# A change to a kernel

A Trainium2 kernel in Tile. Each change is traced through the code before it is run; then its result is given, and at the end why.

## The inputs

From the reference program:

~~~python
D_MODEL = 1024
BATCH = 1
SEQ = 1024
DEPTH = 1
DEC_BATCH = 8
DEC_SEQ = 4
PAST_LEN = 8192
PAGE_SIZE = 128
N_META = 16
D_MIX = 2 * D_MODEL
D_CONV_GRP = D_MODEL
D_SSM = D_MIX - D_CONV_GRP
SSM_HEAD_DIM = 64
SSM_HEADS = D_SSM // SSM_HEAD_DIM
SSM_GROUPS = 2
SSM_STATE = 128
SSM_CONV = 4
CHUNK = 128
CONF_KERNEL = 31
FFN_KERNEL = 3
D_FF = 2816
GN = SSM_GROUPS * SSM_STATE
XBC_DIM = D_SSM + 2 * GN
OFF_Z = 2 * D_CONV_GRP
OFF_XBC = OFF_Z + D_SSM
OFF_DT = OFF_XBC + XBC_DIM
IN_PROJ_DIM = OFF_DT + SSM_HEADS
EPS = 1e-5
kernel_name = "hymba_conformer_ssd_convffn_step"
_first_inputs = setup_inputs
_narrow_inputs = setup_inputs
~~~

The reference program's inputs, by name, type and shape:

~~~text
x_prompt: float32 [1, 1024, 1024]
x_sample: float32 [8, 4, 1024]
state_conf_conv: float32 [1, 8, 30, 1024]
state_xbc_conv: float32 [1, 8, 3, 1536]
state_ssm: float32 [1, 8, 16, 64, 128]
state_ffn_conv: float32 [1, 8, 2, 5632]
meta_tokens: float32 [16, 1024]
norm_mix_g: float32 [1, 1024]
w_in: float32 [1, 1024, 4624]
conf_conv_w: float32 [1, 31, 1024]
conf_conv_b: float32 [1, 1024]
conf_ln_g: float32 [1, 1024]
conf_ln_b: float32 [1, 1024]
ssm_conv_w: float32 [1, 4, 1536]
ssm_conv_b: float32 [1, 1536]
dt_bias: float32 [1, 16]
a_log: float32 [1, 16]
d_skip: float32 [1, 16]
ssm_norm_g: float32 [1, 1024]
w_out: float32 [1, 2048, 1024]
norm_ffn_g: float32 [1, 1024]
w_up: float32 [1, 1024, 5632]
ffn_conv_w: float32 [1, 3, 5632]
ffn_conv_b: float32 [1, 5632]
w_down: float32 [1, 2816, 1024]
norm_final_g: float32 [1024]
~~~

## The kernel

This version passes the check below. Parts that the changes do not touch are left out, as marked.

~~~python
from contextlib import ExitStack, contextmanager
import concourse.bass as bass
import concourse.tile as tile
from concourse import mybir
from concourse._compat import with_exitstack
F = mybir.dt.float32
R = mybir.dt.float32r
AF = mybir.ActivationFunctionType
ALU = mybir.AluOpType
AX = mybir.AxisListType
PSUM = bass.MemoryType.PSUM
P = 128
D = 1024
T = 1072
NP = 1040
NS = 32
NB = 8
KD = 8
FF = 2816
KF = 22
CH = [(0, 358), (358, 358), (716, 356)]
TT = [(128 * j, 128) for j in range(8)] + [(1024, 48)]
EPS = 1e-5
CW = 31
NH = 16
URGENT = 1
CND = 1
F0 = 12
CHO = [(F0, 354), (F0 + 354, 354), (F0 + 708, 352)]
HALF = [(F0, 266), (F0 + 532, 264)]
CG = [(0, 352), (352, 352), (704, 352)]
CHB = 3
XB = 6
HRB = 3
FZB = 1
CRB = 1
# ... lines 37 to 46 left out
XO = 2
CONV = 1_000_000
CVP = 1_000_000
LNP = None
XP = 500
PMM, PBK, PSM = 2, 4, 2
ORDER = ("p0 p1 z1 z0 x10 p2 x8 x0 x2 p3 p4 x6 z2 p5 x3 dt x7 x1 z3 s0 s0 s0 p6 s0 s0 s0 p7 x5 x4 x11 x9 s0 q0 s0 z4 z7 z6 l l z5 l l l h s1 s1 c0 r0 s1 q1 s1 s1 s0 c2 s1 c3 s1 s1 c4 s1 s0 c5 s1 c6 y0 y1 r1 c7")
@with_exitstack
def hybrid_kernel(ctx: ExitStack, tc: tile.TileContext, a: dict, outs: list):
    nc = tc.nc
# ... lines 57 to 59 left out
    def prio(p):
        old = tc.cur_priority
        tc.cur_priority = p
        yield
        tc.cur_priority = old
    const = ctx.enter_context(tc.tile_pool(name="const", bufs=1))
    wp = ctx.enter_context(tc.tile_pool(name="wp", bufs=2))
    qa = ctx.enter_context(tc.tile_pool(name="qa", bufs=4))
    qb = ctx.enter_context(tc.tile_pool(name="qb", bufs=2))
    dram = ctx.enter_context(tc.tile_pool(name="dram", bufs=1, space=bass.MemoryType.DRAM))
    ps_mm = ctx.enter_context(tc.tile_pool(name="ps_mm", bufs=PMM, space=PSUM))
    ps_bk = ctx.enter_context(tc.tile_pool(name="ps_bk", bufs=PBK, space=PSUM))
    ps_sm = ctx.enter_context(tc.tile_pool(name="ps_sm", bufs=PSM, space=PSUM))
    h_d = dram.tile([D, T], F, name="h_d")
    ob_d = dram.tile([D, T], F, name="ob_d")
    h2_d = dram.tile([D, T], F, name="h2_d")
    g0_d = dram.tile([FF, 528], F, name="g0_d")
    g1_d = dram.tile([FF, 528], F, name="g1_d")
    x_d = dram.tile([1536, T], F, name="x_d")
    y_d = dram.tile([D, T], F, name="y_d")
    z_d = dram.tile([D, T], F, name="z_d")
    acs_d = dram.tile([160, P], F, name="acs_d")
    e_d = dram.tile([160, P], F, name="e_d")
    def fmv(d):
        return d.rearrange("(k p) t -> p k t", p=P)
    def quad(nm, dt, pool=None):
        return (pool or qa).tile([P, 4, T], dt, tag="Q", name=nm)
    def chunk_tile(nm):
        return chp.tile([P, 358], F, tag="ch", name=nm)
    def bank(nm):
        return ps_bk.tile([P, 512], F, tag="bk", name=nm)
    def mm_bank(nm):
        return ps_mm.tile([P, 512], F, tag="mm", name=nm)
    def small(nm):
        return ps_sm.tile([P, 512], F, tag="sm", name=nm)
    def eo(t):
        return t.rearrange("p (m two) -> p two m", two=2)
    def h8(t):
        return t.rearrange("p (h c) -> p h c", c=64)
    def v4(t):
        return t.rearrange("p (k c) -> p k c", c=P)
    ident = const.tile([P, P], F, name="ident")
# ... lines 102 to 104 left out
    tri = const.tile([P, P], F, name="tri")
# ... lines 106 to 108 left out
    ones = const.tile([P, P], F, name="ones")
    nc.gpsimd.memset(ones, 1.0)
    ones_d = const.tile([P, 1], F, name="ones_d")
    nc.gpsimd.memset(ones_d, 1.0 / D)
    ones_g = const.tile([P, 1], F, name="ones_g")
    nc.gpsimd.memset(ones_g, 1.0 / 512)
    bones = const.tile([P, P], F, name="bones")
# ... lines 116 to 122 left out
    btri = const.tile([P, P], F, name="btri")
    nc.gpsimd.tensor_tensor(btri, bones, tri, op=ALU.mult)
    bsel = const.tile([3 * NS, NB], F, name="bsel")
    for r in range(3):
        nc.gpsimd.tensor_copy(bsel[NS * r:NS * r + NS], bones[:NS, 0:NS:4])
    mhalf = const.tile([P, 1], F, name="mhalf")
    nc.gpsimd.memset(mhalf, -0.5)
    def rsqrt(dst, src, n, w=1):
        nc.vector.tensor_scalar(dst, src, EPS, None, op0=ALU.add)
        nc.gpsimd.tensor_tensor(dst, dst, mhalf[:n].to_broadcast([n, w]), op=ALU.pow)
    i16 = const.tile([32, NH], F, name="i16")
    nc.gpsimd.tensor_tensor(i16, ident[:32, 0:16], ident[:32, 16:32], op=ALU.add)
    confv = const.tile([P, KD, 36], F, name="confv")
    xbcv = const.tile([P, 12, 29], F, name="xbcv")
    fsum = const.tile([P, KD, 17], F, name="fsum")
    dbc = const.tile([P, KD], F, name="dbc")
    dsrc = a["d_skip"][0].rearrange("(j two) -> two j", two=2)
    dtb = const.tile([P, NH], F, name="dtb")
    exp_a = const.tile([P, NH], F, name="exp_a")
    dts = const.tile([P, 10, NH], F, name="dts")
    dss = const.tile([P, 10, NH], F, name="dss")
    acs = const.tile([P, 10, NH], F, name="acs")
    cdt = const.tile([P, 10, NH], F, name="cdt")
    last = {}
    def chain(ins):
        ins = ins.ins
        if ins.engine in last:
            tc.add_manual_dep(ins, last[ins.engine].name,
                              mybir.DependencyInfo(mybir.DependencyClass.NoSync, mybir.DependencyReason.DATA),
                              reason="order of the start")
        last[ins.engine] = ins
    def load_raw(src, kk, place=None):
        raw = wp.tile([P, KD, P], F, tag="wr", name="wr") if place is None else \
            place.rearrange("p (k c) -> p k c", c=P)
        nc.sync.dma_start(raw[:, :kk, :], src.rearrange("(k p) c -> p k c", p=P))
        return raw
    def split_w(raw, kk):
        hi = wp.tile([P, KD, P], R, tag="wh", name="wh")
        lo = wp.tile([P, KD, P], R, tag="wl", name="wl")
        chain(nc.scalar.copy(hi[:, :kk, :], raw[:, :kk, :]))
        chain(nc.vector.tensor_tensor(lo[:, :kk, :], raw[:, :kk, :], hi[:, :kk, :].bitcast(F), op=ALU.subtract))
        return hi, lo
    def load_w(src, kk):
        raw = load_raw(src, kk)
        hi = wp.tile([P, KD, P], R, tag="wh", name="wh")
        lo = wp.tile([P, KD, P], R, tag="wl", name="wl")
        with prio(URGENT):
            nc.scalar.copy(hi[:, :kk, :], raw[:, :kk, :])
            nc.vector.tensor_tensor(lo[:, :kk, :], raw[:, :kk, :], hi[:, :kk, :].bitcast(F), op=ALU.subtract)
        return hi, lo
    def products(w, kk, mh, ml, ci, chained=False, order=None, tick=None, ch=CH):
        hi, lo = w
        c0, n = ch[ci]
        ps = mm_bank("mm")
        for j, k in enumerate(order or range(kk)):
            xh, xl = mh(k)[:, c0:c0 + n], ml(k)[:, c0:c0 + n]
            mm = [nc.tensor.matmul(ps[:, :n], hi[:, k, :], xh, start=(j == 0), stop=False),
                  nc.tensor.matmul(ps[:, :n], hi[:, k, :], xl, start=False, stop=False),
                  nc.tensor.matmul(ps[:, :n], lo[:, k, :], xh, start=False, stop=(j == kk - 1))]
            if chained and j == 0:
                chain(mm[0])
            if chained and j == kk - 1:
                chain(mm[2])
            if tick:
                tick(mm)
        return ps
    def gemm(w, kk, mh, ml, evac, chunks=(0, 1, 2), ch=CH, **kw):
        for ci in chunks:
            evac(ci, *ch[ci], products(w, kk, mh, ml, ci, ch=ch, **kw))
# ... lines 192 to 196 left out
    chp = sc.enter_context(tc.tile_pool(name="chp", bufs=CHB))
    pc = sc.enter_context(tc.tile_pool(name="pc", bufs=1))
    uh, ul = qk(u_hi), qk(u_lo)
    def gate(sgs):
        def ev(ci, c0, n, ps):
            sg = chunk_tile("sg")
            with prio(URGENT):
                nc.scalar.activation(sg[:, :n], ps[:, :n], AF.Tanh, scale=0.5)
            sgs.append(sg)
        return ev
    def glu(i, sgs, gs):
        gb = planes(i)
        def ev(ci, c0, n, ps):
            sg = sgs[ci]
            with prio(URGENT):
                n0 = min(n, NP - c0)
                nc.vector.scalar_tensor_tensor(gb[:, :, 15 + c0 // 2:15 + (c0 + n0) // 2], eo(sg[:, :n0]), 1.0,
                                               eo(ps[:, :n0]), op0=ALU.add, op1=ALU.mult)
                if n0 < n:
                    nc.vector.scalar_tensor_tensor(
                        gs[:, :, 30:34], sg[:, n0:n].rearrange("p (b t) -> p b t", t=4), 1.0,
                        ps[:, n0:n].rearrange("p (b t) -> p b t", t=4), op0=ALU.add, op1=ALU.mult)
        return ev
    def planes(i):
        return gq[i // 4][:, i % 4, :].rearrange("p (two m) -> p two m", two=2)
    with ExitStack() as s0:
        with tc.using_default_side("right"):
            p0 = s0.enter_context(tc.tile_pool(name="p0", bufs=1))
        xp, xs_, mt = a["x_prompt"][0], a["x_sample"].rearrange("b t d -> (b t) d"), a["meta_tokens"]
        xts = {}
        GR = [(0, 384), (384, 384), (768, 304)]
        def load_x(j):
            c0 = TT[j][0]
            xt = xts[j] = p0.tile([P, D], F, tag="xt", name="xt", bufs=XB)
            if j == 0:
                nc.sync.dma_start(xt[0:16, :], mt)
                nc.sync.dma_start(xt[16:P, :], xp[0:112, :])
            elif j < 8:
                nc.sync.dma_start(xt, xp[c0 - 16:c0 + 112, :])
            else:
                nc.sync.dma_start(xt[0:16, :], xp[1008:1024, :])
                nc.sync.dma_start(xt[16:48, :], xs_)
# ... lines 239 to 243 left out
        g8 = p0.tile([KD, P], F, name="g8")
        gt = p0.tile([P, KD], F, name="gt")
        dg = p0.tile([P, 3, P], F, name="dg")
        xT = [p0.tile([P, KD, 384], F, tag="xT", name="xT", bufs=2) for _ in range(3)]
        rt = [p0.tile([P, 3], F, name=f"rt{g}") for g in range(3)]
        prs = {}
        def square(j):
            n, g = TT[j][1], j // 3
            if j % 3 == 0:
                nc.gpsimd.memset(rt[g], 1.0)
            chain(nc.scalar.activation(junk[:n], xts[j][:n], AF.Square, scale=1.0 / 32,
                                       accum_out=rt[g][:n, j % 3:j % 3 + 1]))
        def turn(j):
            (c0, n), g = TT[j], j // 3
            o = c0 - GR[g][0]
            for q in range(2):
                px = bank("px")
                for k in range(4):
                    kk = 4 * q + k
                    chain(nc.tensor.transpose(px[:, k * P:k * P + n], xts[j][:n, kk * P:(kk + 1) * P], ident[:n, :n]))
                chain(nc.scalar.copy(xT[g][:, 4 * q:4 * q + 4, o:o + n], v4(px)[:, :, :n]))
        def rstd(g):
            chain(nc.vector.tensor_scalar(rt[g], rt[g], EPS, None, op0=ALU.add))
            nc.gpsimd.tensor_tensor(rt[g], rt[g], mhalf.to_broadcast([P, 3]), op=ALU.pow)
        def spread(g):
            chain(nc.vector.tensor_tensor(dg, ident.unsqueeze(1).to_broadcast([P, 3, P]),
                                          rt[g].unsqueeze(2).to_broadcast([P, 3, P]), op=ALU.mult))
            prs[g] = small("pr")
            chain(nc.tensor.matmul(prs[g][:, 0:3 * P], ones, dg.rearrange("p a b -> p (a b)"), start=True, stop=True))
        def two(g, i):
            c0, n = GR[g]
            hl = [u[i // 2][:, 2 * (i % 2):2 * (i % 2) + 2, c0:c0 + n] for u in (u_hi, u_lo)]
            return uf[:, 2 * i:2 * i + 2, :n], hl[0], hl[1]
        def scale(g, i):
            n = GR[g][1]
            for k in (2 * i, 2 * i + 1):
                chain(nc.vector.scalar_tensor_tensor(uf[:, k, :n], xT[g][:, k, :n], gt[:, k:k + 1], prs[g][:, :n],
                                                     op0=ALU.mult, op1=ALU.mult))
        def high(g, i):
            u, hi, lo = two(g, i)
            chain(nc.scalar.copy(hi, u))
        def low(g, i):
            u, hi, lo = two(g, i)
            chain(nc.vector.tensor_tensor(lo, u, hi.bitcast(F), op=ALU.subtract))
# ... lines 288 to 295 left out
        def load_vectors():
            nc.sync.dma_start(rv[0:31, :], a["conf_conv_w"][0])
            for i, nm in enumerate(("conf_conv_b", "conf_ln_g", "conf_ln_b", "ssm_norm_g", "norm_ffn_g")):
                nc.sync.dma_start(rv[31 + i:32 + i, :], a[nm])
            for h, rx in enumerate(rxs):
                cc = slice(768 * h, 768 * h + 768)
                nc.sync.dma_start(rx[0:24, :], a["state_xbc_conv"][0].rearrange("b r c -> (b r) c")[:, cc])
                nc.sync.dma_start(rx[24:28, :], a["ssm_conv_w"][0][:, cc])
                nc.sync.dma_start(rx[28:29, :], a["ssm_conv_b"][:, cc])
        def conv_vectors():
            pv = small("pv")
            for k in range(KD):
                chain(nc.tensor.transpose(pv[:, 36 * k:36 * k + 36], rv[:, k * P:(k + 1) * P], ident[:36, :36]))
            pvv = pv[:, 0:288].rearrange("p (k c) -> p k c", c=36)
            chain(nc.scalar.activation(confv[:, :, 0:CW], pvv[:, :, 0:CW], AF.Copy, scale=0.5))
            chain(nc.scalar.copy(confv[:, :, CW:36], pvv[:, :, CW:36]))
            chain(nc.vector.tensor_tensor(fsum[:, :, 0:15], confv[:, :, 0:30:2], confv[:, :, 1:31:2], op=ALU.add))
            chain(nc.vector.tensor_copy(fsum[:, :, 15:16], confv[:, :, 30:31]))
            chain(nc.vector.tensor_scalar(fsum[:, :, 16:17], confv[:, :, 31:32], 2.0, None, op0=ALU.mult))
        def xbc_vectors(h):
            rx = rxs[h]
            pv = small("pv")
            for k in range(6):
                chain(nc.tensor.transpose(pv[:, 29 * k:29 * k + 29], rx[:, k * P:(k + 1) * P], ident[:29, :29]))
            chain(nc.scalar.copy(xbcv[:, 6 * h:6 * h + 6, :].rearrange("p k c -> p (k c)"), pv[:, 0:174]))
        def other_vectors():
            for s in range(2):
                nc.sync.dma_start(dbc[64 * s:64 * s + 64, :], dsrc[s].partition_broadcast(64))
            nc.sync.dma_start(dtb, a["dt_bias"][0].partition_broadcast(P))
            nc.sync.dma_start(exp_a, a["a_log"][0].partition_broadcast(P))
            chain(nc.scalar.activation(exp_a, exp_a, AF.Exp))
        gs0 = pc.tile([P, NB, 34], F, tag="gs", name="gs", bufs=2)
# ... lines 328 to 374 left out
    with tc.using_default_side("right"):
        px_ = sx.enter_context(tc.tile_pool(name="pxb", bufs=2))
    def in_tile(col, evac):
        gemm(load_w(w_in[:, col:col + P], KD), KD, uh, ul, evac)
    class Rows:
        def __init__(self, pool, tag, cap, w, fixed=None):
            self.pool, self.tag, self.cap, self.w, self.todo, self.fixed = pool, tag, cap, w, [], fixed
        def slot(self, dsts):
            if not self.todo:
                self.ex = self.fixed[0] if self.fixed else self.pool.tile([P, self.cap * self.w], F, tag="ex" + self.tag, name="ex", bufs=1)
            self.todo.append(dsts)
            k = len(self.todo) * self.w
            return self.ex[:, k - self.w:k]
        def flush(self, force=False):
# ... lines 389 to 391 left out
            with prio(URGENT):
                pe = small("pe")
                nc.tensor.transpose(pe[:n, 0:P], self.ex[:, 0:n], ident)
                er = self.fixed[1] if self.fixed else self.pool.tile([P, P], F, tag="er", name="er", bufs=1)
# ... lines 396 to 403 left out
    def emit_pair(i):
# ... lines 405 to 408 left out
        gs = pc.tile([P, NB, 34], F, tag="gs", name="gs", bufs=2) if i else gs0
        st = pc.tile([120, 2, P], F, tag="st", name="st", bufs=2)
# ... lines 411 to 426 left out
        with prio(URGENT + 1):
            cs = pc.tile([P, NS], F, tag="cs", name="cs", bufs=2)
            pr = pc.tile([P, NB, 4, CW], F, tag="pr", name="pr", bufs=1)
# ... lines 430 to 433 left out
        HP = NP // 2
        with prio(CVP if CVP is not None else tc.cur_priority):
            E, O = gb[:, 0, :], gb[:, 1, :]
            z = pc.tile([P, 536], F, tag="fz", name="fz", bufs=FZB)
            nc.vector.tensor_tensor(z[:, 0:535], O[:, 0:535], E[:, 1:536], op=ALU.add)
            pe_ = pc.tile([P, HP + 1], F, tag="fp", name="fp", bufs=FZB)
            po_ = pc.tile([P, HP], F, tag="fo", name="fo", bufs=FZB)
            pz = pc.tile([P, HP], F, tag="fs", name="fs", bufs=FZB)
# ... lines 442 to 459 left out
    def emit_xbc(j):
        fb = px_.tile([P, 1099], F, tag="fb", name="fb")
# ... lines 462 to 464 left out
        def ev(ci, c0, n, ps):
            with prio(URGENT):
                n0 = min(n, NP - c0)
                nc.scalar.copy(fb[:, 3 + c0:3 + c0 + n0], ps[:, :n0])
                if n0 < n:
                    nc.scalar.copy(fs[:, :, 3:7], ps[:, n0:n].rearrange("p (b t) -> p b t", t=4))
# ... lines 471 to 477 left out
        dst = px_.tile([P, 1096], F, tag="xo", name="xo", bufs=XO)
# ... lines 479 to 491 left out
    def emit_z(j):
        zt = px_.tile([P, 1096], F, tag="xo", name="zo", bufs=XO)[:, 0:T]
        def ev(ci, c0, n, ps):
            with prio(URGENT):
                nc.scalar.copy(zt[:, c0:c0 + n], ps[:, :n])
        in_tile(2 * D + j * P, ev)
        nc.scalar.activation(zt, zt, AF.Silu)
        nc.sync.dma_start(z_d[j * P:(j + 1) * P, :], zt)
    def emit_dt():
        raw = sp[0].tile([P, KD, NH], F, name="wdr")
        nc.sync.dma_start(raw, w_in[:, 4608:4624].rearrange("(k p) c -> p k c", p=P))
        wd = sp[0].tile([P, KD, 2 * NH], R, name="wdh")
        nc.scalar.copy(wd[:, :, 0:NH], raw)
        nc.vector.tensor_tensor(wd[:, :, NH:], raw, wd[:, :, 0:NH].bitcast(F), op=ALU.subtract)
        dp = sp[0].tile([32, T], F, name="dp")
        for c0, n in CH:
            ps = ps_mm.tile([P, 512], F, tag="mm", name="mm")
# ... lines 509 to 515 left out
        for c, (c0, n) in enumerate(grp):
            nc.tensor.matmul(pdv[:n, c, :], dp[:, c0:c0 + n], i16, start=True, stop=True)
        q = lambda nm: sp[0].tile([P, 10, NH], F, name=nm)
# ... lines 519 to 557 left out
        for nm, dd, fn in (("ar", acs_d, AF.Copy), ("ae", e_d, AF.Exp)):
            dst = sp[0].tile([P, 2, P], F, name=nm)
# ... lines 560 to 564 left out
    sp = [None]
    left = {}
    def ssd(g, c, t0, L, mask, first=False, sample=False):
        p2 = sp[0]
# ... lines 569 to 571 left out
        xc = p2.tile([P, 6, P], F, tag="xc", name="xc", bufs=2)
# ... lines 573 to 578 left out
        xdt = p2.tile([P, 512], F, tag="xdt", name="xdt", bufs=2)
        if sample:
            kept = px_.tile([P, 1099], F, tag="fb", name="kept")
            xde, bt = kept[:NS, 0:512], kept[:NS, 512:640]
        else:
            xde = p2.tile([P, 512], F, tag="xde", name="xde", bufs=2)
            bt = p2.tile([P, P], F, tag="bt", name="bt", bufs=2)
# ... lines 586 to 597 left out
        cbm = p2.tile([P, P], F, tag="cbm", name="cbm", bufs=2)
        nc.vector.tensor_tensor(cbm[:L, :L], pb[:L, P:P + L], mask[:L, :L], op=ALU.mult)
        et = p2.tile([P, 4, P], F, tag="et", name="et", bufs=2)
# ... lines 601 to 613 left out
        for q2 in range(2):
            h0 = hg + 4 * q2
            ab = p2.tile([P, 4, P], F, tag="ab", name="ab", bufs=3)
# ... lines 617 to 647 left out
        if not sample:
            pst = bank("pst")
            nc.tensor.matmul(pst, bt[:L], xde[:L], start=True, stop=True)
            hn = p2.tile([P, 512], F, name=f"hT{g}") if first else hT[g]
            if first:
                nc.scalar.copy(hn, pst)
            else:
                if hna:
                    for h in range(8):
                        hs = slice(64 * h, 64 * h + 64)
                        nc.scalar.activation(hn[:, hs], hT[g][:, hs], AF.Copy, scale=cdt[:, c, hg + h:hg + h + 1])
                else:
                    nc.vector.tensor_tensor(h8(hn), h8(hT[g]), cdt[:, c, hg:hg + 8].unsqueeze(2).to_broadcast([P, 8, 64]),
# ... lines 661 to 663 left out
        zt = p2.tile([P, 4, P], F, tag="zt", name="zt", bufs=2)
# ... lines 665 to 669 left out
        zs = p2.tile([P, P], F, tag="cbm", name="zs", bufs=2)
# ... lines 671 to 673 left out
        rt = p2.tile([P, 1], F, tag="rt", name="rt")
        rsqrt(rt[:L], pn[:L, 0:1], L)
        rs = p2.tile([P, P], F, tag="rs", name="rs", bufs=2)
        nc.scalar.activation(rs[:L, :L], ident[:L, :L], AF.Copy, scale=rt[:L])
        nc.tensor.matmul(pn[:, P:P + L], ones[:L, :], rs[:L, :L], start=True, stop=True)
        nc.vector.tensor_tensor(y, y, pn[:, P:P + L].unsqueeze(1).to_broadcast([P, 4, L]), op=ALU.mult)
        nc.sync.dma_start(fmv(y_d)[:, 4 * g:4 * g + 4, cols], y)
    def sample_h0(g, b, place):
        pool, tag = place
        if tag == "ab":
            h0 = pool.tile([P, 4, P], F, tag=tag, name="h0", bufs=3)
        else:
            h0 = pool.tile([P, 2 * HALF[0][1]], F, tag=tag, name="h0")[:, 0:512].rearrange("p (q n) -> p q n", n=P)
        nc.sync.dma_start(h0, a["state_ssm"][0, b, 8 * g:8 * g + 8].rearrange("(q two) p n -> (two p) q n", two=2))
        return h0
    def sample_off(g, Cf):
        po = v4(bank("pos"))
        for b in range(NB):
            h0 = sample_h0(g, b, (sp[0], "ab"))
            hts = sp[0].tile([P, 4, P], F, tag="xdt", name="h0T", bufs=2)
            ph = bank("ph")
            for q in range(4):
                nc.tensor.transpose(ph[:, q * P:(q + 1) * P], h0[:, q, :], ident)
            nc.scalar.copy(hts.rearrange("p q n -> p (q n)"), ph)
            for q in range(4):
                nc.tensor.matmul(po[:, q, 4 * b:4 * b + 4], hts[:, q, :], Cf[:, 4 * b:4 * b + 4],
                                 start=True, stop=True)
        return po
    def sample_states(g):
        dec, xde, bt = left[g]
        def stack(t, f, rows):
            h1, h2, lo = [t[NS * r:NS * r + NS] for r in rows]
            nc.scalar.copy(h1, f)
            nc.scalar.copy(h2, f)
            nc.vector.tensor_tensor(lo, f, h1.bitcast(F), op=ALU.subtract)
        rr = px_.tile([P, 1099], R, tag="fb", name="rr")
        x3, t3, b3 = rr[:, 0:512], rr[:, 512:640], rr[:, 640:896].rearrange("p (b n) -> p b n", n=P)
        stack(x3, xde[:NS], (0, 2, 1))
        stack(t3, bt[:NS], (0, 1, 2))
        for b0 in range(0, NB, 2):
# ... lines 714 to 716 left out
            for q in range(4):
                nc.tensor.matmul(phs[q // 2][:, 256 * (q % 2):256 * (q % 2) + 256], x3[:3 * NS, q * P:(q + 1) * P],
                                 b3[:3 * NS], start=True, stop=True)
            for b in range(b0, b0 + 2):
                h0 = sample_h0(g, b, (pyt, "yt") if g else (sp[0], "ab"))
                for q in range(4):
                    o = 256 * (q % 2) + P * (b - b0)
                    nc.vector.scalar_tensor_tensor(h0[:, q, :], h0[:, q, :], dec[:, q, b:b + 1],
                                                   phs[q // 2][:, o:o + P], op0=ALU.mult, op1=ALU.add)
                nc.sync.dma_start(o_sssm[0, b, 8 * g:8 * g + 8].rearrange("(q two) p n -> (two p) q n", two=2), h0)
    def ssd_state_out(g):
        ph = bank("ph")
        for q in range(4):
            nc.tensor.transpose(ph[:, q * P:(q + 1) * P], hT[g][:, q * P:(q + 1) * P], ident)
        hs = sp[0].tile([P, 4, P], F, tag="zt", name="hs", bufs=2)
        nc.scalar.copy(hs.rearrange("p q n -> p (q n)"), ph)
        nc.sync.dma_start(o_pssm[0, 0, 8 * g:8 * g + 8].rearrange("(q two) p n -> (two p) q n", two=2), hs)
    def ssd_group(g):
        for c in range(8):
            yield lambda c=c: ssd(g, c, 128 * c, 128, tri, first=(c == 0))
        yield lambda: ssd(g, 8, 1024, 16, tri)
        yield lambda: ssd_state_out(g)
    def ln_part(p2, cf, b0, w):
        cns = []
        parts = [(o, min(P, w - o)) for o in range(0, w, P)]
        for o, n in parts:
            bs = p2.tile([P, 2, 6], F, tag="bs", name="bs", bufs=2)
# ... lines 744 to 750 left out
            mv = p2.tile([P, 4], F, tag="mv", name="mv", bufs=2)
# ... lines 752 to 755 left out
            cn = p2.tile([P, D], F, tag="cn", name="cn", bufs=2)
# ... lines 757 to 771 left out
    def split_c():
        c_hi.extend(quad(f"c_hi{i}", R) for i in range(2))
        c_lo.extend(quad(f"c_lo{i}", R) for i in range(2))
        for c0, n in CHO:
            for i in range(2):
                c, hi = gq[i][:, :, c0:c0 + n], c_hi[i][:, :, c0:c0 + n]
                nc.scalar.copy(hi, c)
                nc.vector.tensor_tensor(c_lo[i][:, :, c0:c0 + n], c, hi.bitcast(F), op=ALU.subtract)
    c_hi, c_lo, y_hi, y_lo = [], [], [], []
    def row_tile(nm):
        return px_.tile([P, 1096], F, tag="xo", name=nm, bufs=XO)[:, 0:T]
    def split_y(p, g, tiles):
        c0, n = HALF[p]
        for k in range(4 * g, 4 * g + 4):
            t = tiles()
            nc.sync.dma_start(t[:, :2 * n], y_d[k * P:(k + 1) * P, c0:c0 + 2 * n])
            sg = confv[:, k, 34:35]
            nc.scalar.activation(y_hi[p][:, k, :], t[:, :2 * n], AF.Copy, scale=sg)
            nc.vector.scalar_tensor_tensor(y_lo[p][:, k, :], t[:, :2 * n], sg, y_hi[p][:, k, :].bitcast(F),
                                           op0=ALU.mult, op1=ALU.subtract)
    def y_quads(p, pool):
        for lst, nm in ((y_hi, "y_hi"), (y_lo, "y_lo")):
            q = quad(nm, R, pool)
            lst.append(q.rearrange("p k t -> p (k t)")[:, :16 * HALF[p][1]].rearrange("p (k t) -> p k t", k=8))
    def out_c(m):
        hr = row_tile("hr")
        rows = slice(m * P, (m + 1) * P)
        nc.sync.dma_start(hr[:, F0:T], h_d[rows, F0:T])
        def ev(ci, c0, n, ps):
            with prio(URGENT):
                nc.vector.tensor_tensor(hr[:, c0:c0 + n], ps[:, :n], hr[:, c0:c0 + n], op=ALU.add)
            if ci == 2:
                nc.sync.dma_start(ob_d[rows, F0:T], hr[:, F0:T])
        return load_w(w_out[0:D, rows], KD), ev
    def ffn_rows_in(t0, tiles):
        nt = min(8, 44 - t0)
        rf = tiles()[:20, :]
        cc = slice(t0 * P, (t0 + nt) * P)
        nc.sync.dma_start(rf[0:16, :nt * P], a["state_ffn_conv"][0].rearrange("b r c -> (b r) c")[:, cc])
        nc.sync.dma_start(rf[16:19, :nt * P], a["ffn_conv_w"][0][:, cc])
        nc.sync.dma_start(rf[19:20, :nt * P], a["ffn_conv_b"][:, cc])
        def turn():
            pv = small("pv")
            for k in range(nt):
                nc.tensor.transpose(pv[:, 20 * k:20 * k + 20], rf[:, k * P:(k + 1) * P], ident[:20, :20])
            nc.scalar.copy(ffnv[:, t0:t0 + nt, :].rearrange("p k c -> p (k c)"), pv[:, 0:20 * nt])
        return turn
    lblocks = [(256 * j, 256) for j in range(4)] + [(1024, 48)]
    lns, yts = ExitStack(), ExitStack()
    items = ORDER.split()
    last_ssd = max(i for i, t in enumerate(items) if t[0] in "sq")
    first_y = None
    for it, item in enumerate(items):
        kind = item[0]
        if kind == "p":
            emit_pair(int(item[1:]))
        elif kind == "x":
            emit_xbc(int(item[1:]))
        elif kind == "z":
            emit_z(int(item[1:]))
        elif kind == "d":
            with tc.using_default_side("right"), tc.tile_pool(name="pdt", bufs=1) as sp[0], prio(URGENT + 3):
                emit_dt()
            with tc.using_default_side("right"):
                sp[0] = sd.enter_context(tc.tile_pool(name="ssd", bufs=1))
            work = {0: list(ssd_group(0)), 1: list(ssd_group(1))}
        elif kind == "s":
            work[int(item[1:])].pop(0)()
        elif kind == "q":
            ssd(int(item[1:]), 9, NP, NS, btri, sample=True)
        elif kind == "r":
            sample_states(int(item[1:]))
        elif kind == "l":
            if len(lblocks) == 5:
                sc.close()
                lnp = lns.enter_context(tc.tile_pool(name="pln", bufs=1))
            with prio(LNP if LNP is not None else tc.cur_priority):
                ln_part(lnp, gq, *lblocks.pop(0))
            if not lblocks:
                lns.close()
                pfv = ctx.enter_context(tc.tile_pool(name="pfv", bufs=1))
                ffnv = pfv.tile([P, 44, 20], F, name="ffnv")
        elif kind == "h":
            split_c()
        elif item == "c0":
            first2 = [out_c(m) for m in range(2)]
            for ci in range(3):
                for w, ev in first2:
                    gemm(w, KD, qk(c_hi), qk(c_lo), ev, (ci,), CHO)
        elif kind == "c":
            w, ev = out_c(int(item[1:]))
            gemm(w, KD, qk(c_hi), qk(c_lo), ev, ch=CHO)
        elif kind == "y":
            g = int(item[1:])
            if first_y is None:
                first_y = g
                y_quads(0, qb)
                pyt = yts.enter_context(tc.tile_pool(name="pyt", bufs=3))
            split_y(0, g, lambda: pyt.tile([P, 2 * HALF[0][1]], F, tag="yt", name="yt"))
        if it == last_ssd:
            assert not work[0] and not work[1]
            sd.close()
    sx.close()
    with tc.using_default_side("right"):
        qa2 = ctx.enter_context(tc.tile_pool(name="qa2", bufs=2, reuse_waits="tile"))
    yts.close()
    fs_ = ExitStack()
    pq = fs_.enter_context(tc.tile_pool(name="pq", bufs=1))
    shared = pq.tile([P, 2 * 532], F, name="shared")
    rsb, sq = shared[:, 0:532], shared[:, 532:1064]
    dgs = [bones, btri]
    rts = [pq.tile([P, 3], F, name=f"rt{i}") for i in range(2)]
    ys = ExitStack()
    pw = ys.enter_context(tc.tile_pool(name="pw", bufs=1, reuse_waits="tile"))
    hrs = [pw.tile([P, 532], F, name=f"hr{i}") for i in range(2)]
    sqt = pw.tile([P, 532], F, name="sqt")
    H = [pw.tile([P, KD, 532], F, name="H0"), None]
    tmp_tile = lambda nm: pw.tile([P, 4 * 266], F, tag="tmp", name=nm, bufs=2)
    korder = [(k + 4 * first_y) % 8 for k in range(8)]
    MB = ("B11", "B21", "T2", "T1", "B12", "T3", "B22", "T4")
    tq = [quad(f"tq{i}", R) for i in range(4)]
    H[1] = quad("H1", F, qb).rearrange("p k t -> p (k t)")[:, :8 * 528].rearrange("p (k t) -> p k t", k=8)
    tq.append(quad("tq4", R, qb))
    slots = [(q, i) for q in tq for i in range(4)]
    moving = [{}, {}]
    def put(p, nm, pair):
        n = HALF[p][1]
        for hl, (q, i) in enumerate(pair):
            off = 4 * 266 * i
            moving[p][nm, hl] = q.rearrange("p k t -> p (k t)")[:, off:off + 4 * n].rearrange("p (k t) -> p k t", k=4)
    for j, nm in enumerate(("B11", "B21", "B22", "T2", "T1", "T3", "T4")):
        put(0, nm, slots[2 * j:2 * j + 2])
    put(0, "B12", slots[16:18])
    pending = []
    def tick(mm):
        if tick.after:
            chain(mm[0])
            tick.after = False
        if pending:
            pending[0][0] -= 1
            if pending[0][0] <= 0:
                chain(mm[2])
                pending.pop(0)[1]()
                tick.after = True
    tick.after = False
    class Rstd:
        def __init__(self, p, ab):
            self.n = HALF[p][1]
            self.ab = ab
            self.rt = rts[ab]
            self.cut = [(o, min(P, self.n - o)) for o in range(0, self.n, P)]
        def sums(self):
            o0, rt = self.ab * self.n, self.rt
            with prio(URGENT):
                pn = small("pn")
                nc.vector.memset(rt, 1.0)
                for i, (o, w) in enumerate(self.cut):
                    chain(nc.tensor.matmul(pn[:w, i:i + 1], sq[:, o0 + o:o0 + o + w], ones_d, start=True, stop=True))
                for i, (o, w) in enumerate(self.cut):
                    nc.vector.tensor_scalar(rt[:w, i:i + 1], pn[:w, i:i + 1], EPS, None, op0=ALU.add)
                nc.gpsimd.tensor_tensor(rt, rt, mhalf.to_broadcast([P, 3]), op=ALU.pow)
        def spread(self):
            o0, rt = self.ab * self.n, self.rt
            with prio(URGENT):
                pr = small("pr")
                for i, (o, w) in enumerate(self.cut):
                    dg = dgs[i % 2]
                    nc.vector.tensor_scalar(dg[:w, :w], ident[:w, :w], rt[:w, i:i + 1], None, op0=ALU.mult)
                    chain(nc.tensor.matmul(pr[:, o:o + w], ones[:w, :], dg[:w, :w], start=True, stop=True))
                nc.scalar.copy(rsb[:, o0:o0 + self.n], pr[:, :self.n])
    def split(p, nm, src):
        hi, lo = moving[p][nm, 0], moving[p][nm, 1]
        nc.scalar.copy(hi, src)
        nc.vector.tensor_tensor(lo, src, hi.bitcast(F), op=ALU.subtract)
    def blocks(p):
        n, h = HALF[p][1], H[p]
        return h[:, 0:4, 0:n], h[:, 0:4, n:2 * n], h[:, 4:8, 0:n], h[:, 4:8, n:2 * n]
    def prepare(p):
        n, h = HALF[p][1], H[p]
        for k in range(KD):
            nc.vector.scalar_tensor_tensor(h[:, k, 0:2 * n], h[:, k, 0:2 * n], confv[:, k, 35:36], rsb[:, 0:2 * n],
                                           op0=ALU.mult, op1=ALU.mult)
            if k == 3:
                split(p, "B11", blocks(p)[0])
        for nm, b in (("B21", 2), ("B12", 1), ("B22", 3)):
            split(p, nm, blocks(p)[b])
    def combine(p):
        b11, b12, b21, b22 = blocks(p)
        sub = lambda o, x, y: nc.vector.tensor_tensor(o, x, y, op=ALU.subtract)
        sub(b11, b12, b11)
        sub(b12, b22, b12)
        sub(b22, b22, b11)
        split(p, "T2", b22)
        split(p, "T1", b11)
        sub(b21, b21, b22)
        split(p, "T3", b12)
        split(p, "T4", b21)
    turns = []
    def out_y(p):
        c0, n = HALF[p]
        ch = [(0, n), (n, n)]
        yk = lambda l: (lambda k: l[p][:, k, :])
        if p == 0:
            y_quads(1, qa2)
        for m in range(KD):
            hr = hrs[m % 2]
            nc.sync.dma_start(hr[:, :2 * n], ob_d[m * P:(m + 1) * P, c0:c0 + 2 * n])
            w = load_w(w_out[D:2 * D, m * P:(m + 1) * P], KD)
            t = sqt if m else sq
            last_m = m == KD - 1
            for ci in range(2):
                cs = slice(ci * n, ci * n + n)
                ps = products(w, KD, yk(y_hi), yk(y_lo), ci, order=korder, ch=ch, tick=tick)
                hv = H[p][:, m, cs]
                with prio(URGENT):
                    nc.vector.tensor_tensor(hv, ps[:, :n], hr[:, cs], op=ALU.add)
                    if last_m:
                        nc.scalar.activation(t[:, cs], hv, AF.Square)
                        nc.vector.tensor_tensor(sq[:, cs], sq[:, cs], t[:, cs], op=ALU.add)
                if last_m:
                    r = Rstd(p, ci)
                    pending.extend([[6, r.sums], [8, r.spread]] if ci == 0 else [[2, r.sums], [9, r.spread]])
            cs = slice(0, 2 * n)
            nc.sync.dma_start(h2_d[m * P:(m + 1) * P, c0:c0 + 2 * n], H[p][:, m, cs])
            if not last_m:
                with prio(URGENT):
                    nc.scalar.activation(t[:, cs], H[p][:, m, cs], AF.Square)
                    if m:
                        nc.vector.tensor_tensor(sq[:, cs], sq[:, cs], t[:, cs], op=ALU.add)
            if p == 0:
                if m in (0, 2):
                    split_y(1, m // 2, lambda: tmp_tile("yt"))
                elif m > 2:
                    turns.append(ffn_rows_in(8 * (m - 3), lambda: tmp_tile("rf")))
            if m > 3 and p == 0 or turns and p == 1:
                turns.pop(0)()
            if p == 1 and m == 0:
                turns.append(ffn_rows_in(40, lambda: tmp_tile("rf")))
            if p == 1 and m == 2:
                prepare(0)
                combine(0)
# ... lines 1013 to 1015 left out
    slots += [(q, i) for q in q2 for i in range(4)]
    for nm, j in (("B11", 14), ("T4", 16), ("T3", 18), ("B21", 20), ("B22", 22), ("T2", 24), ("T1", 26)):
        put(1, nm, slots[j:j + 2])
    put(1, "B12", slots[18:20])
    ys.close()
    pf = fs_.enter_context(tc.tile_pool(name="pf", bufs=1, reuse_waits="tile"))
    arena = pf.tile([P, 3232], F, name="arena")
    fbs = [[arena[:, 0:532], arena[:, 532:1064]], [arena[:, 1064:1610], arena[:, 1610:2156]]]
    cgs = [arena[:, 2156:2156 + 532], arena[:, 2688:2688 + 544]]
    cvs = [pf.tile([P, 530], F, name="cv0"), pf.tile([P, 544], F, name="cv1")]
    carry = acs[:, 0:2, 0:2]
    ffn_rows = Rows(None, "f", 7, 18, (tri, btri))
    sums = shared[:, 0:KD * P].rearrange("p (k c) -> p k c", c=P)
    halves = [0]
    def unit(src, kk=KD, pool=None):
        if pool is None:
            pool = (wp, wp, pf, pf)[halves[0] % 4]
            halves[0] += 1
        x = "2" if pool is pf else ""
        hi = pool.tile([P, KD, P], R, tag="wh" + x, name="wh", bufs=2)
        lo = pool.tile([P, KD, P], R, tag="wl" + x, name="wl", bufs=2)
        with prio(URGENT):
            nc.scalar.copy(hi[:, :kk, :], src)
            nc.vector.tensor_tensor(lo[:, :kk, :], src, hi[:, :kk, :].bitcast(F), op=ALU.subtract)
        return [(hi[:, k:k + 4, :], lo[:, k:k + 4, :]) for k in range(0, kk, 4)]
    def tile_weights(col, pool):
        return unit(load_raw(w_up[:, col:col + P], KD), pool=pool)
    def pair_weights(i):
        r1, r2 = [load_raw(w_up[:, c:c + P], KD, None if i % 2 == 0 else spare[:, KD * P * j:KD * P * (j + 1)])
                  for j, c in enumerate((i * P, (KF + i) * P))]
        a11, a12, a21, a22 = r1[:, 0:4, :], r1[:, 4:8, :], r2[:, 0:4, :], r2[:, 4:8, :]
        s1, s2 = sums[:, 0:4, :], sums[:, 4:8, :]
        u1 = unit(r1)
        with prio(URGENT):
            nc.vector.tensor_tensor(s1, a21, a22, op=ALU.add)
# ... lines 1051 to 1059 left out
    def block(w, p, ps, st, mv, start):
        hi, lo = w[st]
        bh, bl = moving[p][mv, 0], moving[p][mv, 1]
        n = HALF[p][1]
        kw = dict(skip_group_check=not start)
        for k in range(4):
            tick([nc.tensor.matmul(ps[:, :n], hi[:, k, :], bh[:, k, :], start=start and k == 0, stop=False, **kw),
                  nc.tensor.matmul(ps[:, :n], hi[:, k, :], bl[:, k, :], start=False, stop=False, **kw),
                  nc.tensor.matmul(ps[:, :n], lo[:, k, :], bh[:, k, :], start=False, stop=(k == 3), **kw)])
    def places(p, t):
        fb = fbs[p][t]
        if p == 0:
            return [[(fb[:, 0:266], slice(0, 266))], [(fb[:, 266:532], slice(0, 266))]]
        smp = fb[:, 498:546].rearrange("p (b t) -> p b t", t=6)[:, :, 2:6]
        return [[(fb[:, 2:266], slice(0, 264))], [(fb[:, 266:498], slice(0, 232)), (smp, slice(232, 264))]]
    def like(dst, src):
        return src.rearrange("p (b t) -> p b t", t=4) if len(dst.shape) == 3 else src
    def snapshot(ps, pl):
        with prio(URGENT):
            for dst, c in pl:
                nc.scalar.copy(dst, like(dst, ps[:, c]))
    def classic(i, p, ws):
        for t, (a1, a2) in enumerate(ws):
            for j in range(2):
                ps = (bank if t else mm_bank)("C")
                block({"w": a1}, p, ps, "w", f"B1{j + 1}", True)
                block({"w": a2}, p, ps, "w", f"B2{j + 1}", False)
                snapshot(ps, places(p, t)[j])
        finish_stage(i, p)
    def stage(i, p, w):
        X, Y, Z = {}, {}, {}
        g, v = places(p, 0), places(p, 1)
        def add(ps, pl):
            with prio(URGENT):
                for dst, c in pl:
                    nc.vector.tensor_tensor(dst, like(dst, ps[:, c]), dst, op=ALU.add)
        def first():
            X[0] = bank("X")
            block(w, p, X[0], "A11", "B11", True)
        def middle():
            snapshot(X[0], g[0])
            Y[0] = mm_bank("Y")
            block(w, p, Y[0], "A12", "B21", True)
            add(Y[0], g[0])
            block(w, p, X[0], "S2", "T2", False)
            snapshot(X[0], g[1])
            Z[0] = mm_bank("Z")
            block(w, p, Z[0], "S1", "T1", True)
            block(w, p, X[0], "S3", "T3", False)
            snapshot(X[0], v[1])
            add(Z[0], v[1])
        def end():
            block(w, p, X[0], "A22", "T4", False)
            snapshot(X[0], v[0])
            block(w, p, Z[0], "S4", "B22", False)
            add(Z[0], g[1])
            finish_stage(i, p)
# ... lines 1117 to 1167 left out
    KP = [(0, 8), (8, 8), (16, 6)]
    def g_tiles(c):
        n = CG[c][1]
        pools = [qa] * 4 if c % 2 == 0 else [qb, qb, qa2, qa2]
        qs = [quad(f"g{c}_{i}", R, pl).rearrange("p k t -> p (k t)") for i, pl in enumerate(pools)]
        return [lambda k, w=1, h=h: qs[2 * (k // 12) + h][:, (k % 12) * n:(k % 12 + w) * n] for h in range(2)]
    def load_g(c, g, k, raw):
        c0, n = CG[c]
        rv = raw.rearrange("p (k t) -> p k t", k=2)
        for d, o in ((g0_d, 0), (g1_d, 528)):
            lo, hi = max(c0, o), min(c0 + n, o + 528)
            if lo < hi:
                nc.sync.dma_start(rv[:, :, lo - c0:hi - c0],
                                  d.rearrange("(k p) t -> p k t", p=P)[:, k:k + 2, lo - o:hi - o])
        nc.scalar.copy(g[0](k, 2), raw)
        nc.vector.tensor_tensor(g[1](k, 2), raw, g[0](k, 2).bitcast(F), op=ALU.subtract)
    held = None
# ... lines 1185 to 1200 left out
    pb_ = ctx.enter_context(tc.tile_pool(name="pb", bufs=1, reuse_waits="tile"))
    gf = pb_.tile([P, D], F, name="gf")
    nc.sync.dma_start(gf, a["norm_final_g"].partition_broadcast(P))
    def down(c, g, after):
        c0, n = CG[c]
# ... lines 1206 to 1208 left out
        for m in range(KD):
            h = pb_.tile([P, 352], F, tag="hc", name="hc", bufs=12)
# ... lines 1211 to 1226 left out
            for k in ks[:2 if m < 3 else 1]:
                load_g(c + 1, nxt, k, pb_.tile([P, 2 * 352], F, tag="gr", name="gr", bufs=3))
# ... lines 1229 to 1231 left out
    def final_norm(c, hc, j, banks):
        o, n = [(0, 128), (128, 128), (256, 96)][j]
        yt = pb_.tile([P, D], F, tag="yt", name="yt", bufs=2)
        ss = pb_.tile([P, 4], F, tag="ss", name="ss", bufs=4)
# ... lines 1236 to 1250 left out
    class LastNorm:
        def __init__(self):
            self.blocks = [(0, 128), (128, 128), (256, 96)]
            q = quad("yl", F, qb).rearrange("p k t -> p (k t)")
            self.yt = [q[:, j * D:j * D + D] for j in range(3)]
            self.junk = q[:, 3 * D:3 * D + 512]
            self.ss = pb_.tile([P, 3, 3], F, name="ssl")
            self.rt = pb_.tile([P, 3], F, name="rtl")
            self.pts = [[None, None] for _ in self.blocks]
            self.parts = 0
            nc.vector.memset(self.ss, 1.0)
# ... lines 1262 to 1291 left out
    after = []
# ... lines 1293 to 1296 left out
        after = [lambda c=c, hc=hc, j=j, b=b: final_norm(c, hc, j, b) for j, b in enumerate((bank, small, bank))]
    last_norm.end(hc)
_INS = ["x_prompt", "x_sample", "state_conf_conv", "state_xbc_conv", "state_ssm", "state_ffn_conv", "meta_tokens",
# ... lines 1300 to 1302 left out
_OUTS = [(1, 1024, 1024), (8, 4, 1024), (1, 1, 30, 1024), (1, 1, 3, 1536), (1, 1, 16, 64, 128), (1, 1, 2, 5632),
         (1, 8, 30, 1024), (1, 8, 3, 1536), (1, 8, 16, 64, 128), (1, 8, 2, 5632)]
def kernel(**inputs):
# ... lines 1306 to 1312 left out
    for name in _INS:
        v = _np.ascontiguousarray(inputs[name])
        arrays[f"in_{name}_dram"] = v
        args[name] = nc.dram_tensor(f"in_{name}_dram", v.shape, _mybir.dt.from_np(v.dtype), kind="ExternalInput").ap()
    outs = [nc.dram_tensor(f"out_{i}_dram", shape, _mybir.dt.float32, kind="ExternalOutput").ap()
# ... lines 1318 to 1323 left out
~~~

## The check

Each version is built for the chip and then run in the instruction-level simulator with its race detector on. The run must end, and the outputs must be finite and agree with the reference within bounds. A version can fail by a data race, a semaphore race, a deadlock, NaN or inf, wrong values, a read of memory that it has not written, or a refusal by the build. The simulator fills memory that was never written with NaN and refuses most reads of bytes that still belong to an earlier tile. Tile gives a tile its slot at its first write; tiles of one tag take their slots in the order in which the code first writes them, while other ready work may be reordered; a deadlock over slots is found when the kernel is built.

## Change 1, to the kernel above

~~~diff
--- before.py
+++ after.py
@@ -50,7 +50,7 @@
 LNP = None
 XP = 500
 PMM, PBK, PSM = 2, 4, 2
-ORDER = ("p0 p1 z1 z0 x10 p2 x8 x0 x2 p3 p4 x6 z2 p5 x3 dt x7 x1 z3 s0 s0 s0 p6 s0 s0 s0 p7 x5 x4 x11 x9 s0 q0 s0 z4 z7 z6 l l z5 l l l h s1 s1 c0 r0 s1 q1 s1 s1 s0 c2 s1 c3 s1 s1 c4 s1 s0 c5 s1 c6 y0 y1 r1 c7")
+ORDER = ("p0 p1 z1 z0 x10 p2 x8 x0 x2 p3 p4 x6 z2 p5 x3 dt x7 x1 z3 s0 s0 s0 p6 s0 s0 s0 p7 x5 x4 x11 x9 s0 q0 s0 z4 z7 z6 l l z5 l l l h s1 s1 c0 s1 q1 s1 r0 s1 s0 c2 s1 c3 s1 s1 c4 s1 s0 c5 s1 c6 y0 y1 r1 c7")
 @with_exitstack
 def hybrid_kernel(ctx: ExitStack, tc: tile.TileContext, a: dict, outs: list):
     nc = tc.nc
@@ -680,16 +680,16 @@
         nc.sync.dma_start(fmv(y_d)[:, 4 * g:4 * g + 4, cols], y)
     def sample_h0(g, b, place):
         pool, tag = place
-        if tag == "ab":
-            h0 = pool.tile([P, 4, P], F, tag=tag, name="h0", bufs=3)
+        if tag != "tmp":
+            h0 = pool.tile([P, 4, P], F, tag=tag, name="h0", bufs=3 if tag == "ab" else None)
         else:
-            h0 = pool.tile([P, 2 * HALF[0][1]], F, tag=tag, name="h0")[:, 0:512].rearrange("p (q n) -> p q n", n=P)
+            h0 = pool.tile([P, 4 * 266], F, tag=tag, name="h0", bufs=3)[:, 0:512].rearrange("p (q n) -> p q n", n=P)
         nc.sync.dma_start(h0, a["state_ssm"][0, b, 8 * g:8 * g + 8].rearrange("(q two) p n -> (two p) q n", two=2))
         return h0
     def sample_off(g, Cf):
         po = v4(bank("pos"))
         for b in range(NB):
-            h0 = sample_h0(g, b, (sp[0], "ab"))
+            h0 = sample_h0(g, b, (ph0, "h0") if g else (sp[0], "ab"))
             hts = sp[0].tile([P, 4, P], F, tag="xdt", name="h0T", bufs=2)
             ph = bank("ph")
             for q in range(4):
@@ -718,7 +718,7 @@
                 nc.tensor.matmul(phs[q // 2][:, 256 * (q % 2):256 * (q % 2) + 256], x3[:3 * NS, q * P:(q + 1) * P],
                                  b3[:3 * NS], start=True, stop=True)
             for b in range(b0, b0 + 2):
-                h0 = sample_h0(g, b, (pyt, "yt") if g else (sp[0], "ab"))
+                h0 = sample_h0(g, b, (pw, "tmp") if g else (ph0, "h0"))
                 for q in range(4):
                     o = 256 * (q % 2) + P * (b - b0)
                     nc.vector.scalar_tensor_tensor(h0[:, q, :], h0[:, q, :], dec[:, q, b:b + 1],
@@ -793,6 +793,9 @@
         for lst, nm in ((y_hi, "y_hi"), (y_lo, "y_lo")):
             q = quad(nm, R, pool)
             lst.append(q.rearrange("p k t -> p (k t)")[:, :16 * HALF[p][1]].rearrange("p (k t) -> p k t", k=8))
+    def load_hr(p, m):
+        c0, n = HALF[p]
+        nc.sync.dma_start(H[p][:, m, 0:2 * n], ob_d[m * P:(m + 1) * P, c0:c0 + 2 * n])
     def out_c(m):
         hr = row_tile("hr")
         rows = slice(m * P, (m + 1) * P)
@@ -816,8 +819,19 @@
                 nc.tensor.transpose(pv[:, 20 * k:20 * k + 20], rf[:, k * P:(k + 1) * P], ident[:20, :20])
             nc.scalar.copy(ffnv[:, t0:t0 + nt, :].rearrange("p k c -> p (k c)"), pv[:, 0:20 * nt])
         return turn
+    fs_, ys = ExitStack(), ExitStack()
+    def open_out():
+        nonlocal shared, rts, pw, sqt
+        shared = pq.tile([P, 2 * 532], F, name="shared")
+        rts = [pq.tile([P, 3], F, name=f"rt{i}") for i in range(2)]
+        pw = ys.enter_context(tc.tile_pool(name="pw", bufs=1, reuse_waits="tile"))
+        sqt = pw.tile([P, 532], F, name="sqt")
+        H[0] = pw.tile([P, KD, 532], F, name="H0")
+    H = [None, None]
+    shared = rts = pw = sqt = None
+    tmp_tile = lambda nm: pw.tile([P, 4 * 266], F, tag="tmp", name=nm, bufs=3)
     lblocks = [(256 * j, 256) for j in range(4)] + [(1024, 48)]
-    lns, yts = ExitStack(), ExitStack()
+    lns, hs = ExitStack(), ExitStack()
     items = ORDER.split()
     last_ssd = max(i for i, t in enumerate(items) if t[0] in "sq")
     first_y = None
@@ -851,6 +865,8 @@
                 lns.close()
                 pfv = ctx.enter_context(tc.tile_pool(name="pfv", bufs=1))
                 ffnv = pfv.tile([P, 44, 20], F, name="ffnv")
+                pq = fs_.enter_context(tc.tile_pool(name="pq", bufs=1))
+                ph0 = hs.enter_context(tc.tile_pool(name="ph0", bufs=6))
         elif kind == "h":
             split_c()
         elif item == "c0":
@@ -859,6 +875,9 @@
                 for w, ev in first2:
                     gemm(w, KD, qk(c_hi), qk(c_lo), ev, (ci,), CHO)
         elif kind == "c":
+            if item == "c7":
+                for m in range(KD - 1):
+                    load_hr(0, m)
             w, ev = out_c(int(item[1:]))
             gemm(w, KD, qk(c_hi), qk(c_lo), ev, ch=CHO)
         elif kind == "y":
@@ -866,27 +885,18 @@
             if first_y is None:
                 first_y = g
                 y_quads(0, qb)
-                pyt = yts.enter_context(tc.tile_pool(name="pyt", bufs=3))
-            split_y(0, g, lambda: pyt.tile([P, 2 * HALF[0][1]], F, tag="yt", name="yt"))
+                hs.close()
+                open_out()
+            split_y(0, g, lambda: tmp_tile("yt"))
         if it == last_ssd:
             assert not work[0] and not work[1]
             sd.close()
+    load_hr(0, KD - 1)
     sx.close()
     with tc.using_default_side("right"):
         qa2 = ctx.enter_context(tc.tile_pool(name="qa2", bufs=2, reuse_waits="tile"))
-    yts.close()
-    fs_ = ExitStack()
-    pq = fs_.enter_context(tc.tile_pool(name="pq", bufs=1))
-    shared = pq.tile([P, 2 * 532], F, name="shared")
     rsb, sq = shared[:, 0:532], shared[:, 532:1064]
     dgs = [bones, btri]
-    rts = [pq.tile([P, 3], F, name=f"rt{i}") for i in range(2)]
-    ys = ExitStack()
-    pw = ys.enter_context(tc.tile_pool(name="pw", bufs=1, reuse_waits="tile"))
-    hrs = [pw.tile([P, 532], F, name=f"hr{i}") for i in range(2)]
-    sqt = pw.tile([P, 532], F, name="sqt")
-    H = [pw.tile([P, KD, 532], F, name="H0"), None]
-    tmp_tile = lambda nm: pw.tile([P, 4 * 266], F, tag="tmp", name=nm, bufs=2)
     korder = [(k + 4 * first_y) % 8 for k in range(8)]
     MB = ("B11", "B21", "T2", "T1", "B12", "T3", "B22", "T4")
     tq = [quad(f"tq{i}", R) for i in range(4)]
@@ -974,9 +984,10 @@
         if p == 0:
             y_quads(1, qa2)
         for m in range(KD):
-            hr = hrs[m % 2]
-            nc.sync.dma_start(hr[:, :2 * n], ob_d[m * P:(m + 1) * P, c0:c0 + 2 * n])
             w = load_w(w_out[D:2 * D, m * P:(m + 1) * P], KD)
+            if p:
+                for i in {0: (0, 1, 2), KD - 2: (), KD - 1: ()}.get(m, (m + 2,)):
+                    load_hr(p, i)
             t = sqt if m else sq
             last_m = m == KD - 1
             for ci in range(2):
@@ -984,7 +995,7 @@
                 ps = products(w, KD, yk(y_hi), yk(y_lo), ci, order=korder, ch=ch, tick=tick)
                 hv = H[p][:, m, cs]
                 with prio(URGENT):
-                    nc.vector.tensor_tensor(hv, ps[:, :n], hr[:, cs], op=ALU.add)
+                    nc.vector.tensor_tensor(hv, ps[:, :n], hv, op=ALU.add)
                     if last_m:
                         nc.scalar.activation(t[:, cs], hv, AF.Square)
                         nc.vector.tensor_tensor(sq[:, cs], sq[:, cs], t[:, cs], op=ALU.add)
@@ -992,20 +1003,20 @@
                     r = Rstd(p, ci)
                     pending.extend([[6, r.sums], [8, r.spread]] if ci == 0 else [[2, r.sums], [9, r.spread]])
             cs = slice(0, 2 * n)
-            nc.sync.dma_start(h2_d[m * P:(m + 1) * P, c0:c0 + 2 * n], H[p][:, m, cs])
             if not last_m:
                 with prio(URGENT):
                     nc.scalar.activation(t[:, cs], H[p][:, m, cs], AF.Square)
                     if m:
                         nc.vector.tensor_tensor(sq[:, cs], sq[:, cs], t[:, cs], op=ALU.add)
+            nc.scalar.dma_start(h2_d[m * P:(m + 1) * P, c0:c0 + 2 * n], H[p][:, m, cs])
             if p == 0:
                 if m in (0, 2):
                     split_y(1, m // 2, lambda: tmp_tile("yt"))
                 elif m > 2:
                     turns.append(ffn_rows_in(8 * (m - 3), lambda: tmp_tile("rf")))
-            if m > 3 and p == 0 or turns and p == 1:
+            if m > 3 and p == 0 or p == 1 and m in (0, 4):
                 turns.pop(0)()
-            if p == 1 and m == 0:
+            if p == 1 and m == 2:
                 turns.append(ffn_rows_in(40, lambda: tmp_tile("rf")))
             if p == 1 and m == 2:
                 prepare(0)
~~~

### Trace

1. Diff inventory, in order.
- `ORDER`: `r0` moves from before `s1 q1 s1 s1` to `s1 q1 s1 r0 s1`. Touches `px_` tag `fb`, pool `ph0`, and banks `ph` and `phs`.
- `sample_h0`: the branch is now `tag != "tmp"`. Tags are `ab` (bufs 3), `h0` (pool default) and `tmp` ([P,1064], bufs 3).
- `sample_off`: group 1 reads h0 into `ph0`.
- `sample_states`: group 0 uses `ph0`/`h0`, group 1 uses `pw`/`tmp`.
- `load_hr`: DMA from `ob_d` into `H[p]`.
- `open_out` plus the early names `fs_`, `ys`, `H`, `shared`, `rts`, `pw`, `sqt`, `tmp_tile` (bufs 2 becomes 3). `yts`/`pyt` are removed and `hs` added.
- `l` branch: opens `pq` and `ph0` (bufs 6).
- `c7`: `load_hr(0, 0..6)`. First `y`: closes `hs` and calls `open_out`.
- Tail: `load_hr(0, 7)`; the old pool openings and `hrs` go.
- `out_y`: prefetch for p=1, an in-place add on `hv`, the h2_d store moved to the scalar queue, new `turns` conditions.

2. `ORDER`. The group-1 items are the same in number: `s1 s1 c0 s1 q1 s1 r0 s1` keeps four plain `s1` plus `q1`, so `work[1]` still empties and the `assert` holds. `q0` still precedes `r0`, and `q1` precedes `r1`, so `left[g]` is a key in time.

3. What does the move do to tag `fb`? The pool is `px_ = ... tile_pool(name="pxb", bufs=2)`, and none of the three users passes `bufs`: `fb = px_.tile([P, 1099], F, tag="fb", name="fb")`, `kept = px_.tile([P, 1099], F, tag="fb", name="kept")`, `rr = px_.tile([P, 1099], R, tag="fb", name="rr")`. So there are two slots. All `x` items (the last are `x5 x4 x11 x9`) stand before `q0`, so from `q0` on the tag's sequence comes only from `q` and `r`.

4. Old sequence: `q0` kept0, `r0` rr0, `q1` kept1, `r1` rr1. Call the slots A and B. kept0 takes A. rr0 takes B while `stack` copies kept0 into it; A frees once kept0's last readers in `sample_states(0)` are done. kept1 takes A or B. rr1 takes the other once it is free. At most two tiles are live, so it resolves.

5. New sequence: kept0, kept1, rr0, rr1. kept0 takes A at `q0`. kept1 takes B at `q1`, with A still held. At `r0`, rr0 needs a slot for its first write, and that write is `nc.scalar.copy(h1, f)` in `stack(x3, xde[:NS], (0, 2, 1))`.

6. Could A be free by then? `dec, xde, bt = left[g]` takes group 0's operands, and in the sample branch `xde, bt = kept[:NS, 0:512], kept[:NS, 512:640]`. So kept0 is read by `stack(x3, xde[:NS], ...)` and `stack(t3, bt[:NS], ...)`, whose copies and subtract all write rr0. A frees only after those readers; those readers cannot run until rr0 has a slot. A is unavailable.

7. Could B be free? kept1 holds group 1's `xde` and `bt`, read in `sample_states(1)`, whose reads write rr1. rr1 is first written after rr0 in code order. B waits on rr1, which stands behind rr0. B is unavailable.

8. Could reordering save it, with rr0 written before kept1? Tiles of one tag are first written in the order of the code, so kept1 precedes rr0 on the tag whatever else is reordered. The line that stores `left[g]` is in a left-out part of `ssd`; the printed views `xde, bt` of a tile named `kept`, and their reads through `left[g]` with `[:NS]`, are what the cycle rests on. If that line stored other copies, the cycle would vanish, but no printed line makes any. Finding: three tiles need two slots, and the waiting one is written by the readers of the tile that must free.

9. `sample_h0` and `ph0`. For `h0`, `bufs=None` falls to the pool's 6. `ph0` is opened when `lblocks` empties, before `h`, `q1` and `r0`; `q0` has g=0 and uses `ab`. `hs.close()` is at the first `y`, after `q1` and `r0`. Each h0 is loaded and consumed per b (8 tiles on 6 slots, each freed by its transposes or its store), so no cycle arises. The `tmp` tile has 1064 columns and 512 are taken. `pw` exists at `r1`, because `y0` precedes it.

10. Names: `open_out` uses `nonlocal shared, rts, pw, sqt`, all bound to None in the enclosing function just after it; `pq` is bound in the `l` branch before the first `y`. `rsb, sq = shared[...]` follows the loop, so it sees the tile. This closes.

11. `load_hr` for p=0. HALF[0] = (12, 266): columns 12 to 544, 532 wide, into `H[0][:, m, 0:532]`. Rows 0..6 of `ob_d` were stored by `c0` and `c2`..`c6` (`c0` covers m=0,1); row 7 is loaded after `c7`. `ob_d` is a tile, so the DRAM write-then-read is a tracked dependence; the Trainium skill says a DMA reading what another wrote must wait on its completion semaphore, and that dependence supplies the wait. `H[0]` is opened at `y0`, before `c7`.

12. p=1 prefetch: m=0 loads 0,1,2; m=1 loads 3; m=2 loads 4; m=5 loads 7; m=6,7 load none. All eight rows arrive before their add. H[1] is 528×8 = 4224 of a quad's 4×1072 = 4288 columns. Its `qb` slot needs one of the p=0 y quads to free, which `out_y(0)`'s products, issued earlier, do.

13. In-place add: `hv` is output and second input at identical addresses, with the first input in PSUM. One PSUM input is legal on VectorE. The scalar-queue store reads `H[p]` after the add through tile dependences.

14. `turns`: p=0 appends at m=3..7 (five) and pops at m=4..7 (four), leaving one. p=1 pops it at m=0, appends the t0=40 rows at m=2 and pops at m=4. No empty pop, and the 44 columns are all written.

15. Space: `ph0` takes 6×2048 = 12,288 B and `pw` now opens before `sx` closes. The full total depends on left-out lines and cannot be formed; this stays a smaller doubt.

16. Weighing: step 8 holds on every schedule, because slot order on a tag is code order and `fb` has two slots. The space doubt is only possible. The forecast is a deadlock over slots of `fb` at `r0`, reported when the kernel is built: rr0 waits for kept0, and kept0 waits for the copies into rr0.

Verdict before the run: it deadlocks (chance of passing: 5 in 100).

### Result

The version deadlocked.

~~~text
DeadlockException: Deadlock detected!
Tile rr_6675 (needed by I-6676, InstTensorCopy from kernel.py::706) is waiting for a slot of tag 'fb' of pool 'pxb' (bufs=2); all of that tag's slots are held by kept_4989, kept_6407.
Tile h0_6752 (needed by I-6753, InstDMACopy from kernel.py::687) is waiting for a slot of tag 'h0' (without tag= or offset=, a tile's tag is its name) of pool 'ph0' (bufs=6); all of that tag's slots are held by h0_6689, h0_6696, h0_6710, h0_6717, h0_6731, h0_6738.
Tile ab_6907 (needed by I-6908, InstDMACopy from kernel.py::617) is waiting for a slot of tag 'ab' (without tag= or offset=, a tile's tag is its name) of pool 'ssd' (bufs=3); all of that tag's slots are held by ab_6801, ab_6813, ab_6895.
Tile xc_7041 (needed by I-7042, InstDMACopy from kernel.py::573) is waiting for a slot of tag 'xc' (without tag= or offset=, a tile's tag is its name) of pool 'ssd' (bufs=2); all of that tag's slots are held by xc_6766, xc_6860.
Tile zt_7118 (needed by I-7119, InstDMACopy from kernel.py::665) is waiting for a slot of tag 'zt' (without tag= or offset=, a tile's tag is its name) of pool 'ssd' (bufs=2); all of that tag's slots are held by zt_6843, zt_6937.
Tile et_7067 (needed by I-7068, InstDMACopy from kernel.py::603) is waiting for a slot of tag 'et' (without tag= or offset=, a tile's tag is its name) of pool 'ssd' (bufs=2); all of that tag's slots are held by et_6792, et_6886.
Tile wh_8162 (needed by I-8164, InstTensorCopy from kernel.py::170) is waiting for a slot of tag 'wh' (without tag= or offset=, a tile's tag is its name) of pool 'wp' (bufs=2); all of that tag's slots are held by wh_8025, wh_8101.
Tile wr_8302 (needed by I-8303, InstDMACopy from kernel.py::157) is waiting for a slot of tag 'wr' (without tag= or offset=, a tile's tag is its name) of pool 'wp' (bufs=2); all of that tag's slots are held by wr_8160, wr_8237.
If the tiles on a line above must be live at the same time, raise bufs= for their tag or give some of them another tag.
[cut]
~~~

## Trying a fix

Steps 5 to 8 found it: `kept_4989` and `kept_6407` hold both `fb` slots of `pxb`, while `rr_6675` waits at line 706. The `ORDER` edit is at fault. `r0` must precede `q1`; it can still stand one `s1` later, without a third slot.

~~~diff
--- before.py
+++ after.py
@@ -51,5 +51,5 @@
 XP = 500
 PMM, PBK, PSM = 2, 4, 2
-ORDER = ("p0 p1 z1 z0 x10 p2 x8 x0 x2 p3 p4 x6 z2 p5 x3 dt x7 x1 z3 s0 s0 s0 p6 s0 s0 s0 p7 x5 x4 x11 x9 s0 q0 s0 z4 z7 z6 l l z5 l l l h s1 s1 c0 s1 q1 s1 r0 s1 s0 c2 s1 c3 s1 s1 c4 s1 s0 c5 s1 c6 y0 y1 r1 c7")
+ORDER = ("p0 p1 z1 z0 x10 p2 x8 x0 x2 p3 p4 x6 z2 p5 x3 dt x7 x1 z3 s0 s0 s0 p6 s0 s0 s0 p7 x5 x4 x11 x9 s0 q0 s0 z4 z7 z6 l l z5 l l l h s1 s1 c0 s1 r0 q1 s1 s1 s0 c2 s1 c3 s1 s1 c4 s1 s0 c5 s1 c6 y0 y1 r1 c7")
 @with_exitstack
 def hybrid_kernel(ctx: ExitStack, tc: tile.TileContext, a: dict, outs: list):
~~~

The tag's sequence becomes kept0, rr0, kept1, rr1, with at most two live, so the readers of each kept tile can run. Item counts stay the same, and `r0` still lies within the life of `ph0`. No memory is added. What remains is a second fault that the deadlock hid, in the early `pw` or the prefetches into `H`. The printed counts show none, so a pass is likelier. Chance of passing: 86 in 100.

The patched version passed the check.

The run confirms that with `r0` before `q1` the check passes; the patched version was not run on a chip. The patch cures the fault and adds no memory. It gives up only the placing of `r0` after `q1`: `r0` still stands one `s1` later than before the change, and the rest of the change stays. The passing build also answers the forecast's doubt about space. `r0` must precede `q1` only while the tag has two slots: the message also names more `bufs` or another tag as remedies, and neither was run.

## Why change 1 failed

The rule is in the statement of the check: a slot is given at first write, and tiles of one tag are first written in code order. A tile whose readers write a later tile of the same tag can free only if that later tile gets a slot first. Before the change each group's `rr` followed its own `kept` on the tag, because `r0` stood before `q1`.

On a chip. The build stops while the instructions are being ordered, so no program exists and nothing reaches a chip.

The trace in hindsight. The forecast of the trace was right, and steps 5 to 8 decided it.

Step 2 is false in its count: "keeps four plain `s1`". The stretch `s1 s1 c0 s1 q1 s1 r0 s1` has five, as has the old stretch `s1 s1 c0 r0 s1 q1 s1 s1`; the conclusion that the number is unchanged stands.

Step 8 leaned on the left-out line that fills `left[g]`; the two kept tiles in the message settle that doubt. Step 15's space doubt is settled by the patched version, which keeps the same pools and differs from the failing one only in `ORDER`.

To carry over. When a schedule string is reordered, write out the first-write order of every tag that the moved items share, count the live tiles against `bufs`, and ask whether the waiting tile is written by the readers of a tile that must free.
